# A change to a kernel

A Trainium2 kernel in raw Bass. Each change is traced through the code before it is run; then its result is given, and at the end why.

## The inputs

From the reference program:

~~~python
D_MODEL = 1024
BATCH = 1
SEQ = 512
DEPTH = 1
N_META = 16
DN_HEADS = 8
DN_HEAD_DIM = 128
DN_WIDTH = DN_HEADS * DN_HEAD_DIM
DN_CONV = 4
CHUNK = 64
SC_WIDTH = D_MODEL
SC_CONV = 3
D_FF = -(-8 * D_MODEL // (3 * 256)) * 256
EPS = 1e-6
PROJ_WIDTHS = (DN_WIDTH, DN_WIDTH, DN_WIDTH, DN_WIDTH, DN_HEADS, DN_HEADS,
               SC_WIDTH, SC_WIDTH, SC_WIDTH, D_MODEL, D_MODEL)
IN_WIDTH = sum(PROJ_WIDTHS)
kernel_name = "hybrid_gdn_shortconv_meta_block"
_drawn_inputs = setup_inputs
def setup_inputs(seed: int = 0) -> dict:
    key = jax.random.key(seed)
    ks = jax.random.split(key, 20)
    f32 = jnp.float32
    def nrm(k, shape, scale):
        return jax.random.normal(k, shape, f32) * scale
    def gain(k, shape):
        return 1.0 + 0.02 * jax.random.normal(k, shape, f32)
    dt = jnp.exp(jax.random.uniform(ks[5], (DEPTH, DN_HEADS), f32, np.log(1e-3), np.log(1e-1)))
    return {
        "x": nrm(ks[0], (BATCH, SEQ, D_MODEL), 1.0),
        "meta_tokens": nrm(ks[1], (N_META, D_MODEL), 1.0),
        "norm1": gain(ks[2], (DEPTH, D_MODEL)),
        "w_in": nrm(ks[3], (DEPTH, D_MODEL, IN_WIDTH), D_MODEL ** -0.5),
        "conv_qkv": nrm(ks[4], (DEPTH, DN_CONV, 3 * DN_WIDTH), DN_CONV ** -0.5),
        "a_log": jnp.log(jax.random.uniform(ks[6], (DEPTH, DN_HEADS), f32, 1.0, 16.0)),
        "dt_bias": dt + jnp.log(-jnp.expm1(-dt)),
        "o_norm": gain(ks[7], (DEPTH, DN_HEAD_DIM)),
        "w_dn_out": nrm(ks[8], (DEPTH, DN_WIDTH, D_MODEL), DN_WIDTH ** -0.5),
        "conv_sc": nrm(ks[9], (DEPTH, SC_CONV, SC_WIDTH), SC_CONV ** -0.5),
        "w_sc_out": nrm(ks[10], (DEPTH, SC_WIDTH, D_MODEL), SC_WIDTH ** -0.5),
        "w_o": nrm(ks[11], (DEPTH, D_MODEL, D_MODEL), D_MODEL ** -0.5),
        "norm2": gain(ks[12], (DEPTH, D_MODEL)),
        "w_gate_up": nrm(ks[13], (DEPTH, D_MODEL, 2 * D_FF), D_MODEL ** -0.5),
        "w_down": nrm(ks[14], (DEPTH, D_FF, D_MODEL), D_FF ** -0.5),
        "final_norm": gain(ks[15], (D_MODEL,)),
    }
def setup_inputs(seed=0):
    import zlib
    import numpy as np
    out = dict(_drawn_inputs(seed))
    spreads = {}
    factors = {'norm1': 2.668, 'o_norm': 28.74, 'norm2': 13.072, 'final_norm': 8.188}
    for name, (base, spread) in spreads.items():
        noise = np.random.default_rng([zlib.crc32(name.encode()), seed]).standard_normal(out[name].shape)
        drawn = base * np.exp(spread * noise) if base else spread * noise
        out[name] = __import__('jax').numpy.asarray(drawn.astype(out[name].dtype))
    for name, factor in factors.items():
        out[name] = (out[name] * factor).astype(out[name].dtype)
    return out
~~~

## The kernel

This version passes the check below. Parts that the changes do not touch are left out, as marked.

~~~python
from contextlib import ExitStack
import concourse.bass as bass
from concourse import mybir
D = 1024
T = 512
META = 16
L = META + T
HALF = L // 2
HEADS = 8
FF = 2816
KT = D // 128
FT = FF // 128
NJ = T // 128
EPS = 1e-6
LEVELS = [2, 4, 8, 16, 32, 64]
META_LEVELS = 3
BLOCKS = [(kind, h) for h in range(HEADS) for kind in ("q", "k", "v", "z", "c", "u", "b")]
BLOCKS += [(kind, m) for m in range(KT) for kind in ("gb", "sc")]
BLOCKS += [("ga", 0)] + [x for m in range(KT - 1) for x in (("ga", m + 1), ("dn", m))] + [("dn", KT - 1)]
BLOCKS += [("wo", m) for m in range(KT)]
BLOCKS += [(kind, m) for m in range(FT) for kind in ("gate", "up")]
MAIN = len(BLOCKS)
DOWN = FT * KT // 8
STREAM = MAIN + DOWN
AT = {b: n for n, b in enumerate(BLOCKS)}
WIDE = ("q", "k", "v", "c", "u")
CONV = ("q", "k", "v", "u")
STEPS = 28
PRE = 20
DELTA_FROM = 4
NORM1, NORM2, NORMF = 0, 8, 16
CQKV = 24
CSC = CQKV + 24 * 4
ONORM = CSC + 8 * 3
ALOG = ONORM + 1
DTB = ALOG + 8
NSMALL = DTB + 8
CI, CONE, CTRI, CREV, CLEV = 0, 1, 2, 3, 4
NCONST = CLEV + 1 + len(LEVELS)
GATES = [b for b in BLOCKS if b[0] in ("gb", "ga")]
DOWN_ENDS = {MAIN + (FT * m + FT - 1) // 8 + 1: m for m in range(KT)}
def conv_number(kind, h):
    return 4 * h + CONV.index(kind)
def gate_number(kind, m):
    return GATES.index((kind, m))
def hybrid_block_kernel(nc, h_t, w_stream, w_ba, small, consts, out):
    f32 = mybir.dt.float32
    f32r = mybir.dt.float32r
    ALU = mybir.AluOpType
    ACT = mybir.ActivationFunctionType
    ctx = ExitStack()
    with ctx:
        def sem(name):
            return ctx.enter_context(nc.semaphore(name))
        def sb(name, shape, dt=f32, where=ctx):
            return where.enter_context(nc.sbuf_tensor(name, shape, dt))
        bank = [ctx.enter_context(nc.psum_tensor(f"bank{i}", [128, 512], f32)) for i in range(8)]
        big = [bank[0:2], bank[2:4]]
        dbank = bank[4:8]
        cst = sb("cst", [128, NCONST, 128])
        ident, ones, tri, rev = (cst[:, c, :] for c in (CI, CONE, CTRI, CREV))
        sm = sb("sm", [128, NSMALL])
        w_raw = sb("w_raw", [128, 3, 1024])
        w_hi = sb("w_hi", [128, 2, 1024], f32r)
# ... lines 65 to 69 left out
        x_hi = sb("x_hi", [128, KT, L], f32r, mix_mem)
        x_lo = sb("x_lo", [128, KT, L], f32r, mix_mem)
        yb_hi = sb("yb_hi", [128, KT, T], f32r, mix_mem)
        yb_lo = sb("yb_lo", [128, KT, T], f32r, mix_mem)
        h_in = sb("h_in", [128, KT, L], f32, mix_mem)
        raw = sb("raw", [128, 2, 3 + L], f32, mix_mem)
        cv = sb("cv", [128, 2, L], f32, mix_mem)
# ... lines 77 to 80 left out
        qkv = sb("qkv", [128, 3, L], f32, mix_mem)
        zs = sb("zs", [128, 2, T], f32, mix_mem)
        tile4 = [128, NJ, 128]
        xt = sb("xt", [128, 2, NJ, 128], f32, mix_mem)
        xd = sb("xd", tile4, f32, mix_mem)
# ... lines 86 to 110 left out
        wba = sb("wba", [128, KT * 16], f32, mix_mem)
        wba_hi = sb("wba_hi", [128, KT, 16], f32r, mix_mem)
        wba_lo = sb("wba_lo", [128, KT, 16], f32r, mix_mem)
# ... lines 114 to 120 left out
        mkdec = sb("mkdec", [META, 128], f32, mix_mem)
        mvb = sb("mvb", [META, 128], f32, mix_mem)
        mvnew = wba[0:META, :]
        sq1, xnf = qkv, cv
        rs1 = cbuf
        mixb = h_in
        mix_mem.close()
        ffn_mem = ctx.enter_context(ExitStack())
        f_hi = sb("f_hi", [128, FT, T], f32r, ffn_mem)
# ... lines 130 to 139 left out
        const_in, small_in, ba_in = sem("const_in"), sem("small_in"), sem("ba_in")
# ... lines 141 to 144 left out
        xlo_even, q_squared, k_squared, km_sums, km_copied, k_sums, q_sums, mt_ready, u_updated, t_updated = (
            sem(n) for n in ("xlo_even", "q_squared", "k_squared", "km_sums", "km_copied", "k_sums", "q_sums", "mt_ready",
                             "u_updated", "t_updated"))
        rs1_ready, k_root, q_root, o_root = (sem(n) for n in ("rs1_ready", "k_root", "q_root", "o_root"))
# ... lines 149 to 151 left out
        block_done = sem("block_done")
        x_squared, x_sums, xn_ready, xhi_ready, xlo_ready = (
            sem(n) for n in ("x_squared", "x_sums", "xn_ready", "xhi_ready", "xlo_ready"))
        zeroed = sem("zeroed")
        wba_hi_ready, wba_ready, ba_done, eb_ready, az_ready, ln_ready, g_ready, cums_done, exps_ready, tokens_ready = (
            sem(n) for n in ("wba_hi_ready", "wba_ready", "ba_done", "eb_ready", "az_ready", "ln_ready", "g_ready",
                             "cums_done", "exps_ready", "tokens_ready"))
# ... lines 159 to 161 left out
        yb_ready, ybhi_ready, yblo_ready = sem("yb_ready"), sem("ybhi_ready"), sem("yblo_ready")
        qk_squared, v_turned, diag_ready, vb_ready, qk_sums, gc_spread = (
            sem(n) for n in ("qk_squared", "v_turned", "diag_ready", "vb_ready", "qk_sums", "gc_spread"))
        q_ready, k_ready, egc_ready, dif_ready, xd_ready = (
            sem(n) for n in ("q_ready", "k_ready", "egc_ready", "dif_ready", "xd_ready"))
# ... lines 167 to 186 left out
        def cols(ap, b, which):
            return ap.rearrange("p (g two b) -> p g two b", two=2, b=b)[:, :, which, :]
        def flat(t):
            return t[:, :, :].rearrange("p j c -> p (j c)")
        def per_chunk(t, h, first=0, n=NJ):
            return t[:, first:first + n, h].unsqueeze(2).broadcast_to([128, n, 128])
        def all_chunks(m):
            return m.unsqueeze(1).broadcast_to([128, NJ, 128])
        def wait_result_read(engine, kind, m):
            if kind in ("q", "k", "v"):
                engine.wait_ge(raw_ready, 3 * m + ("q", "k", "v").index(kind) + 1)
            elif kind in ("gb", "ga"):
                engine.wait_ge(ge_ready, gate_number(kind, m) + 1)
            else:
                engine.wait_ge({"z": zs_ready, "c": c_ready, "u": c_used, "b": yb_ready, "sc": mixb_ready, "dn": dn_gated,
                                "wo": h1_ready, "gate": tg_ready, "up": f_ready}[kind], m + 1)
        def wait_gate_used(engine, i):
            kind, m = GATES[i]
            engine.wait_ge({"gb": mixb_ready, "ga": dn_gated}[kind], m + 1)
        block = ctx.enter_context(nc.Block())
        @block.sync
        def _(sp):
            for part in range(4):
                sp.dma_start(h_in[:, 2 * part:2 * part + 2, :], h_t[:, 2 * part:2 * part + 2, :]).then_inc(h_loaded[part], 16)
            for n in range(STREAM):
                if n >= 3:
                    sp.wait_ge(wlo_ready, 2 * (n - 2))
                sp.dma_start(w_raw[:, n % 3, :], w_stream[n, :, :]).then_inc(w_in[n % 3], 16)
            for m in range(KT):
                sp.wait_ge(y_ready, m + 1)
                sp.dma_start(out[:, m, :], h1[:, m, :]).then_inc(stored, 16)
            sp.wait_ge(stored, 16 * KT)
        @block.gpsimd
        def _(pool):
            chain = [0]
            def link(ins):
                chain[0] += 1
                ins.then_inc(pool_chain, 1)
                pool.wait_ge(pool_chain, chain[0])
            def mult(to, a, b):
                return nc.gpsimd.tensor_tensor(to, a, b, ALU.mult)
            nc.gpsimd.memset(raw[:, :, 0:3], 0.0)
            nc.gpsimd.memset(eps[:, 0:1], EPS)
            nc.gpsimd.memset(eps[:, 1:2], 128 * EPS)
            nc.gpsimd.memset(mpb[:, :, :], 0.0).then_inc(zeroed, 1)
            def split_weights(n, half):
                at = slice(512 * half, 512 * half + 512)
                pool.wait_ge(whi_ready, 2 * n + half + 1)
                if n >= 2:
                    pool.wait_ge(block_done, n - 1)
                nc.gpsimd.tensor_tensor(w_lo[:, n % 2, at], w_raw[:, n % 3, at], w_hi[:, n % 2, at].bitcast(f32),
                                        ALU.subtract).then_inc(wlo_ready, 1)
            split_weights(0, 0)
            split_weights(0, 1)
            for k in range(1, KT, 2):
                pool.wait_ge(xhi_ready, k + 1)
                nc.gpsimd.tensor_tensor(x_lo[:, k, :], xnf[:, k % 2, 0:L], x_hi[:, k, :].bitcast(f32),
                                        ALU.subtract).then_inc(xlo_ready, 1)
            def delta_steps():
                for h in range(-1, HEADS):
                    for step in range(0 if h >= 0 else PRE, STEPS):
                        if step == 0:
                            pool.wait_ge(a_ready, h + 1)
                            mult(alev[:, 0, :, :], am[:, :, :], all_chunks(cst[:, CLEV + 1, :])).then_inc(alev_ready, 1)
                        if step == 1:
                            nc.gpsimd.memset(cols(flat(pb[:, 0, :, :]), LEVELS[0], 0), 0.0).then_inc(pb_cleared, 1)
                            pool.wait_ge(ma_ready, h + 1)
                            link(mult(mt[:, :], ma[:, :], cst[0:META, CLEV, 0:META]))
                            nc.gpsimd.tensor_tensor(mt[:, :], ident[0:META, 0:META], mt[:, :], ALU.subtract)
                            for l in range(META_LEVELS):
                                ins = mult(malev[:, l, :], ma[:, :], cst[0:META, CLEV + 1 + l, 0:META])
                            ins.then_inc(mt_ready, 1)
                        if step == 2:
                            mult(alev[:, 1, :, :], am[:, :, :], all_chunks(cst[:, CLEV + 2, :])).then_inc(alev_ready, 1)
                            nc.gpsimd.memset(cols(flat(pb[:, 1, :, :]), LEVELS[1], 0), 0.0).then_inc(pb_cleared, 1)
                        if step == 3:
                            pool.wait_ge(q_ready, h + 1)
                            pool.wait_ge(egc_ready, h + 1)
                            mult(flat(qdec), flat(eg), qkv[:, 0, META:L]).then_inc(qdec_ready, 1)
                        if 4 <= step <= 10 and step % 2 == 0:
                            l = (step - 4) // 2
                            pool.wait_ge(du_done, len(LEVELS) * h + l + 1)
                            nc.gpsimd.memset(cols(flat(pb[:, l % 2, :, :]), LEVELS[l + 2], 0), 0.0).then_inc(pb_cleared, 1)
                            mult(alev[:, l % 2, :, :], am[:, :, :], all_chunks(cst[:, CLEV + 3 + l, :])).then_inc(alev_ready, 1)
                        if step == 22 and h + 1 < HEADS:
                            pool.wait_ge(tokens_ready, 1)
                            if h >= 0:
                                pool.wait_ge(ds_done, (NJ - 1) * (h + 1))
                            nc.gpsimd.tensor_tensor(dg[:, :, :], all_chunks(ident), per_chunk(gc, h + 1, 1), ALU.mult)
                            nc.gpsimd.tensor_tensor(mdg[:, :], ident[0:META, 0:META],
                                                    gc[0:META, 0, h + 1:h + 2].broadcast_to([META, META]),
                                                    ALU.mult).then_inc(diag_ready, 1)
                        if step == 27 and h >= 0:
                            pool.wait_ge(oghi_ready, h + 1)
                            nc.gpsimd.tensor_tensor(og_lo[:, h, :], flat(xd), og_hi[:, h, :].bitcast(f32),
                                                    ALU.subtract).then_inc(oglo_ready, 1)
                        yield
# ... lines 284 to 316 left out
        def _(act):
            chain = [0]
            def link(ins):
                chain[0] += 1
                ins.then_inc(act_chain, 1)
                act.wait_ge(act_chain, chain[0])
            def copy(to, x):
                return nc.scalar.activation(to, x, ACT.Copy)
            def inverse_root(to, sums, scale, eps_column):
                link(nc.scalar.activation(to, sums, ACT.Ln, scale=scale, bias=eps[:, eps_column:eps_column + 1]))
                return nc.scalar.activation(to, to, ACT.Exp, scale=-0.5)
            nc.scalar.preload_act_table_set("natural_log_exp_and_others")
            act.dma_start(cst[:, :, :], consts[:, :, :]).then_inc(const_in, 16)
            act.dma_start(sm[:, :], small[:, :]).then_inc(small_in, 16)
            act.dma_start(wba[:, :], w_ba[:, :]).then_inc(ba_in, 16)
            for k in range(KT):
                act.wait_ge(h_loaded[k // 2], 16)
                if k >= 2:
                    act.wait_ge(x_sums, k - 1)
                nc.scalar.activation(sq1[:, k % 2, :], h_in[:, k, :], ACT.Square).then_inc(x_squared, 1)
            act.wait_ge(x_sums, KT)
            act.wait_ge(zeroed, 1)
# ... lines 339 to 341 left out
            def split_weights(n, half):
                at = slice(512 * half, 512 * half + 512)
                act.wait_ge(w_in[n % 3], 16 * (n // 3 + 1))
                if n >= 2:
                    act.wait_ge(block_done, n - 1)
                copy(w_hi[:, n % 2, at], w_raw[:, n % 3, at]).then_inc(whi_ready, 1)
            split_weights(0, 0)
            split_weights(0, 1)
            for k in range(KT):
                act.wait_ge(xn_ready, k + 1)
                copy(x_hi[:, k, :], xnf[:, k % 2, 0:L]).then_inc(xhi_ready, 1)
            act.wait_ge(ba_in, 16)
            copy(wba_hi[:, :, :].rearrange("p k c -> p (k c)"), wba[:, :]).then_inc(wba_hi_ready, 1)
            def token_factors():
                act.wait_ge(ba_done, 1)
                ba = dbank[0][:, 0:16 * (NJ + 1)].rearrange("p (j c) -> p j c", c=16)
                nc.scalar.activation(beta[:, :, :], ba[:, :, 0:HEADS], ACT.Exp, scale=-1.0).then_inc(eb_ready, 1)
                act.wait_ge(small_in, 16)
                nc.scalar.activation(nea[:, :], sm[:, ALOG:ALOG + HEADS], ACT.Exp).then_inc(eb_ready, 1)
                act.wait_ge(az_ready, 1)
                link(nc.scalar.activation(ga2[:, :, :], ga1[:, :, :], ACT.Abs))
                link(nc.scalar.activation(ga2[:, :, :], ga2[:, :, :], ACT.Exp, scale=-1.0))
                nc.scalar.activation(ga2[:, :, :], ga2[:, :, :], ACT.Ln, bias=1.0).then_inc(ln_ready, 1)
            def token_decays():
                act.wait_ge(cums_done, 1)
                cums = dbank[1]
                nc.scalar.activation(be[:, :, :], cums[:, 0:32].rearrange("p (j c) -> p j c", c=HEADS), ACT.Exp)
                nc.scalar.activation(erev[:, 1:, :], cums[:, 32:64].rearrange("p (j c) -> p j c", c=HEADS), ACT.Exp)
                nc.scalar.activation(etot[:, :, :], cums[:, 64:96].rearrange("p (j c) -> p j c", c=HEADS), ACT.Exp)
                nc.scalar.activation(gc[:, 1:, :], cums[:, 0:32].rearrange("p (j c) -> p j c", c=HEADS), ACT.Copy)
                nc.scalar.activation(gc[0:META, 0, :], cums[0:META, 96:104], ACT.Copy)
                nc.scalar.activation(erev[0:META, 0, :], cums[0:META, 104:112], ACT.Exp).then_inc(exps_ready, 1)
            def delta_steps():
                for h in range(-1, HEADS):
                    nxt = h + 1
                    for step in range(0 if h >= 0 else PRE, STEPS):
# ... lines 378 to 406 left out
                        if nxt < HEADS:
# ... lines 408 to 410 left out
                            if step == 21:
                                act.wait_ge(qkv_ready, 3 * nxt + 2)
                                nc.scalar.activation(sqm[:, :], qkv[:, 1, 0:META], ACT.Square)
                                nc.scalar.activation(flat(am), qkv[:, 1, META:L], ACT.Square).then_inc(k_squared, 1)
                            if step == 24:
                                act.wait_ge(k_sums, nxt + 1)
                                act.wait_ge(km_copied, nxt + 1)
                                inverse_root(sqm[:, :], sqm[:, :], 1.0, 0)
                                inverse_root(flat(am), dbank[2][:, :], 1.0, 0).then_inc(k_root, 1)
                                act.wait_ge(q_sums, nxt + 1)
                                inverse_root(flat(xd), dbank[0][:, :], 1.0, 0).then_inc(q_root, 1)
                                act.wait_ge(dif_ready, nxt + 1)
                                xtn = flat(xt[:, nxt % 2, :, :])
                                nc.scalar.activation(xtn, xtn, ACT.Exp, scale=-1.0).then_inc(xd_ready, 1)
                                nc.scalar.activation(flat(eg), dbank[1][:, :], ACT.Exp).then_inc(egc_ready, 1)
                        if h >= 0:
                            if step == 24:
                                act.wait_ge(o_done, h + 1)
                                nc.scalar.activation(flat(osq), dbank[3][:, :], ACT.Square).then_inc(o_squared, 1)
                            if step == 25:
                                act.wait_ge(o_sums, h + 1)
                                inverse_root(flat(osq), dbank[2][:, :], 1.0, 1).then_inc(o_root, 1)
                            if step == 27:
                                act.wait_ge(ogf_ready, h + 1)
# ... lines 435 to 486 left out
            def silu(kind, h):
                i = ("q", "k", "v").index(kind)
                c = conv_number(kind, h)
                act.wait_ge(conv_ready, c + 1)
                if h:
                    act.wait_ge(qdec_ready, h)
                    act.wait_ge(qk_done, h)
                nc.scalar.activation(qkv[:, i, :], cv[:, c % 2, :], ACT.Silu).then_inc(qkv_ready, 1)
            delta = delta_steps()
            for n in range(STREAM + 1):
                chores = evacuate(n - 1, *BLOCKS[n - 1]) if 1 <= n <= MAIN else iter(())
                for q in range(4):
                    if n >= DELTA_FROM:
                        next(delta, None)
                    next(chores, None)
                    if q in (1, 2) and n + 1 < STREAM:
                        split_weights(n + 1, q - 1)
                    if q == 3 and 2 <= n and n - 2 < MAIN and BLOCKS[n - 2][0] in ("q", "k", "v"):
                        silu(*BLOCKS[n - 2])
                if n == 1:
                    token_factors()
                if n == 2:
                    token_decays()
# ... lines 510 to 521 left out
        def _(dve):
            chain = [0]
            def link(ins):
                chain[0] += 1
                ins.then_inc(dve_chain, 1)
                dve.wait_ge(dve_chain, chain[0])
            def mult(to, a, b):
                return nc.vector.tensor_tensor(to, a, b, ALU.mult)
            dve.wait_ge(small_in, 16)
            link(nc.vector.tensor_scalar(on_scaled[:, :], sm[:, ONORM:ONORM + 1], float(128) ** 0.5, None, ALU.mult))
            dve.wait_ge(rs1_ready, 1)
            for k in range(KT):
                if k >= 2:
                    dve.wait_ge(xlo_ready if k % 2 else xlo_even, k // 2)
                nc.vector.scalar_tensor_tensor(xnf[:, k % 2, :], h_in[:, k, :], sm[:, NORM1 + k:NORM1 + k + 1], rs1[:, :],
                                               ALU.mult, ALU.mult).then_inc(xn_ready, 1)
                if k % 2 == 0:
                    dve.wait_ge(xhi_ready, k + 1)
                    nc.vector.tensor_tensor(x_lo[:, k, :], xnf[:, k % 2, 0:L], x_hi[:, k, :].bitcast(f32),
                                            ALU.subtract).then_inc(xlo_even, 1)
            dve.wait_ge(wba_hi_ready, 1)
            nc.vector.tensor_tensor(wba_lo[:, :, :].rearrange("p k c -> p (k c)"), wba[:, :],
                                    wba_hi[:, :, :].rearrange("p k c -> p (k c)").bitcast(f32), ALU.subtract).then_inc(wba_ready, 1)
            def token_factors():
                dve.wait_ge(ba_done, 1)
                dve.wait_ge(eb_ready, 1)
                ba = dbank[0][:, 0:16 * (NJ + 1)].rearrange("p (j c) -> p j c", c=16)
                dtb = sm[:, DTB:DTB + HEADS].unsqueeze(1).broadcast_to([128, NJ + 1, HEADS])
                nc.vector.tensor_tensor(ga1[:, :, :], ba[:, :, HEADS:16], dtb, ALU.add).then_inc(az_ready, 1)
                dve.wait_ge(eb_ready, 2)
                link(nc.vector.tensor_scalar(beta[:, :, :], beta[:, :, :], 1.0, None, ALU.add))
                link(nc.vector.reciprocal(beta[:, :, :], beta[:, :, :]))
                link(nc.vector.tensor_scalar(nea[:, :], nea[:, :], -1.0, None, ALU.mult))
                dve.wait_ge(ln_ready, 1)
                link(nc.vector.tensor_scalar(ga1[:, :, :], ga1[:, :, :], 0.0, None, ALU.max))
                link(nc.vector.tensor_tensor(ga1[:, :, :], ga1[:, :, :], ga2[:, :, :], ALU.add))
                mult(g[:, :, :], ga1[:, :, :], nea[:, :].unsqueeze(1).broadcast_to([128, NJ + 1, HEADS])).then_inc(g_ready, 1)
            def token_decays():
                dve.wait_ge(exps_ready, 1)
                mult(be[:, :, :], be[:, :, :], beta[:, 1:, :]).then_inc(tokens_ready, 1)
            def delta_steps():
                def chunks(t):
                    return t[:, :].rearrange("p (j c) -> p j c", c=128)
                mbank = dbank[2]
                for h in range(-1, HEADS):
                    nxt = h + 1
                    for step in range(0 if h >= 0 else PRE, STEPS):
# ... lines 569 to 618 left out
                                                           ALU.mult, ALU.add).then_inc(state_ready, 1)
                        if nxt < HEADS:
                            xtn = xt[:, nxt % 2, :, :]
                            if step == 24:
                                dve.wait_ge(gc_spread, nxt + 1)
                                link(nc.vector.tensor_tensor(xtn, chunks(dbank[1]), per_chunk(gc, nxt, 1), ALU.subtract))
                                nc.vector.scalar_tensor_tensor(flat(xtn), flat(xtn), -1.0, flat(xtn), ALU.mult,
                                                               ALU.max).then_inc(dif_ready, 1)
                                dve.wait_ge(k_root, nxt + 1)
                                mult(qkv[:, 1, 0:META], qkv[:, 1, 0:META], sqm[:, :])
                                mult(qkv[:, 1, META:L], qkv[:, 1, META:L], flat(am)).then_inc(k_ready, 1)
                                dve.wait_ge(q_root, nxt + 1)
                                nc.vector.scalar_tensor_tensor(qkv[:, 0, META:L], qkv[:, 0, META:L], float(128) ** -0.5, flat(xd),
                                                               ALU.mult, ALU.mult).then_inc(q_ready, 1)
                            if step == 25:
                                dve.wait_ge(xd_ready, nxt + 1)
                                dve.wait_ge(k_ready, nxt + 1)
                                mult(am[:, :, :], xtn, per_chunk(beta, nxt, 1)).then_inc(xb_ready, 1)
                                mult(xtn, xtn, all_chunks(tri)).then_inc(xt_ready, 1)
                            if step == 26:
                                dve.wait_ge(v_turned, nxt + 1)
                                mult(vb[:, :, :], chunks(dbank[0]), per_chunk(beta, nxt, 1)).then_inc(vb_ready, 1)
                        if step == 26 and h >= 0:
                            if nxt < HEADS:
                                dve.wait_ge(q_ready, nxt + 1)
                            dve.wait_ge(o_root, h + 1)
                            link(nc.vector.scalar_tensor_tensor(flat(xd), dbank[3][:, :], on_scaled[:, 0:1], flat(osq), ALU.mult,
# ... lines 646 to 724 left out
            for n in range(STREAM + 1):
# ... lines 726 to 728 left out
                        next(delta, None)
                    next(chores, None)
                next(chores, None)
                if n == 1:
                    token_factors()
                if n == 2:
                    token_decays()
# ... lines 736 to 747 left out
        def _(pe):
            def mm(o, w, x, start=True, stop=True):
                return nc.tensor.matmul(o, w, x, start=start, stop=stop)
            def products(outs, n, tile, x_h, x_l, first, last):
                wh = w_hi[:, n % 2, tile * 128:(tile + 1) * 128]
                wl = w_lo[:, n % 2, tile * 128:(tile + 1) * 128]
                for w, xs, a in ((wh, x_h, 0), (wh, x_l, 1), (wl, x_h, 2)):
                    for o, x in zip(outs, xs):
                        ins = mm(o, w, x, start=first and a == 0, stop=last and a == 2)
                return ins
            pe.wait_ge(const_in, 16)
            for k in range(KT):
                pe.wait_ge(x_squared, k + 1)
                for s in range(2):
                    ins = mm(big[0][s][:, 0:HALF], ones, sq1[:, k % 2, s * HALF:(s + 1) * HALF], start=k == 0, stop=k == KT - 1)
                ins.then_inc(x_sums, 1)
            def token_projections():
                pe.wait_ge(wba_ready, 1)
                for j in range(NJ + 1):
                    at = slice(0, 128) if j == 0 else slice(META + 128 * (j - 1), META + 128 * j)
                    o = dbank[0][:, 16 * j:16 * j + 16]
                    for k in range(KT):
                        mm(o, x_hi[:, k, at], wba_hi[:, k, :], start=k == 0, stop=False)
                        mm(o, x_hi[:, k, at], wba_lo[:, k, :], start=False, stop=False)
                        ins = mm(o, x_lo[:, k, at], wba_hi[:, k, :], start=False, stop=k == KT - 1)
                ins.then_inc(ba_done, 1)
            def token_sums():
                pe.wait_ge(g_ready, 1)
                gs = g[:, 1:, :].rearrange("p j h -> p (j h)")
                mm(dbank[1][:, 0:32], tri, gs)
                mm(dbank[1][:, 32:64], rev, gs)
                mm(dbank[1][:, 64:96], ones, gs)
                mm(dbank[1][0:META, 96:104], tri[0:META, 0:META], g[0:META, 0, :])
                mm(dbank[1][0:META, 104:112], rev[0:META, 0:META], g[0:META, 0, :]).then_inc(cums_done, 1)
            def delta_steps():
# ... lines 783 to 787 left out
                for h in range(-1, HEADS):
                    nxt = h + 1
                    for step in range(0 if h >= 0 else PRE, STEPS):
# ... lines 791 to 893 left out
                        if nxt < HEADS:
                            if step == 21:
                                if h < 0:
                                    pe.wait_ge(tokens_ready, 1)
                                pe.wait_ge(q_squared, nxt + 1)
                                mm(dbank[0][:, :], ones, flat(xd)).then_inc(q_sums, 1)
                            if step == 24:
                                pe.wait_ge(diag_ready, nxt + 1)
                                pe.wait_ge(km_copied, nxt + 1)
                                if h >= 0:
                                    pe.wait_ge(vn_ready, NJ * (h + 1))
                                mm(dbank[1][:, :], ones, flat(dg)).then_inc(gc_spread, 1)
                        if step == 25 and h >= 0:
                            pe.wait_ge(o_squared, h + 1)
                            if nxt < HEADS:
                                pe.wait_ge(k_root, nxt + 1)
                            mm(dbank[2][:, :], ones, flat(osq)).then_inc(o_sums, 1)
                        if step == 26 and nxt < HEADS:
                            pe.wait_ge(q_root, nxt + 1)
                            pe.wait_ge(qkv_ready, 3 * nxt + 3)
                            for j in range(NJ):
# ... lines 915 to 918 left out
            for n, (kind, m) in enumerate(BLOCKS):
                x_h, x_l = {"sc": (yb_hi, yb_lo), "dn": (og_hi, og_lo), "wo": (yb_hi, yb_lo), "gate": (og_hi, og_lo),
                            "up": (og_hi, og_lo)}.get(kind, (x_hi, x_lo))
                if n >= 2:
                    wait_result_read(pe, *BLOCKS[n - 2])
                if kind == "sc":
                    pe.wait_ge(yblo_ready, KT)
                if kind == "dn":
                    pe.wait_ge(oglo_ready, KT)
                if kind == "wo":
                    pe.wait_ge(yblo_ready, 2 * KT)
                if kind in WIDE:
                    parts = [slice(0, HALF), slice(HALF, L)]
                    outs = [big[n % 2][s][:, 0:HALF] for s in range(2)]
# ... lines 933 to 936 left out
                for k in range(KT):
                    if k % 4 == 0:
                        pe.wait_ge(wlo_ready, 2 * n + k // 4 + 1)
                    if n == 0:
                        pe.wait_ge(xlo_ready if k % 2 else xlo_even, k // 2 + 1)
                    if kind == "gate" and m == 0:
                        pe.wait_ge(hnlo_ready, k + 1)
                    ins = products(outs, n, k, [x_h[:, k, s] for s in parts], [x_l[:, k, s] for s in parts], k == 0, k == KT - 1)
                    if k == KT - 1:
                        ins.then_inc(block_done, 1)
                    if k % 2 and n >= DELTA_FROM:
                        next(delta, None)
                if n == 0:
                    token_projections()
                if n == 1:
                    token_sums()
                if kind == "gate" and m == 0:
                    pe.wait_ge(sqa_ready, KT)
                    mm(dbank[0][:, :], ones, sqa[:, :]).then_inc(h_sums, 1)
            for d in range(DOWN):
                n = MAIN + d
# ... lines 958 to 975 left out
def kernel(x, meta_tokens, norm1, w_in, conv_qkv, a_log, dt_bias, o_norm, w_dn_out, conv_sc, w_sc_out, w_o, norm2,
# ... lines 977 to 980 left out
    def tiles(w):
        w = np.asarray(w)
        return w.reshape(w.shape[0] // 128, 128, w.shape[1] // 128, 128).transpose(2, 1, 0, 3).reshape(
            w.shape[1] // 128, 128, w.shape[0])
    def vector(v):
        return np.asarray(v).reshape(-1, 128).T
# ... lines 987 to 990 left out
    mats = {k: tiles(win[:, start[k]:start[k] + D]) for k in names if k != "ba"}
    gu = np.asarray(w_gate_up[0])
    mats |= {"sc": tiles(w_sc_out[0]), "dn": tiles(w_dn_out[0]), "wo": tiles(w_o[0]),
             "gate": tiles(gu[:, :FF]), "up": tiles(gu[:, FF:])}
# ... lines 995 to 997 left out
    w_ba = win[:, start["ba"]:start["ba"] + 16].reshape(KT, 128, 16).transpose(1, 0, 2).reshape(128, KT * 16)
# ... lines 999 to 1001 left out
    small = np.concatenate([vector(norm1[0]), vector(norm2[0]), vector(final_norm), cq, cs, vector(o_norm[0]),
                            np.broadcast_to(np.asarray(a_log[0]), (128, HEADS)),
                            np.broadcast_to(np.asarray(dt_bias[0]), (128, HEADS))], axis=1)
    r = np.arange(128)
    row, col = r[:, None], r[None, :]
    consts = [row == col, (row == col) | True, row <= col, row > col]
    for b in [1] + LEVELS:
        consts.append((row // (2 * b) == col // (2 * b)) & (row // b % 2 == 1) & (col // b % 2 == 0))
    consts = np.stack(consts, axis=1).astype(np.float32)
# ... lines 1011 to 1013 left out
    args = [nc.dram_tensor(k, a.shape, mybir.dt.from_np(a.dtype), kind="ExternalInput").ap() for k, a in arrays.items()]
    out = nc.dram_tensor("out", (128, KT, T), mybir.dt.float32, kind="ExternalOutput").ap()
# ... lines 1016 to 1019 left out
~~~

## The check

Each version is built for the chip and then run in the instruction-level simulator with its race detector on. The run must end, and the outputs must be finite and agree with the reference within bounds. A version can fail by a data race, a semaphore race, a deadlock, NaN or inf, wrong values, a read of memory that it has not written, or a refusal by the build. The simulator fills memory that was never written with NaN and refuses most reads of bytes that still belong to an earlier tile.

## Change 1, to the kernel above

~~~diff
--- before.py
+++ after.py
@@ -35,8 +35,9 @@
 ALOG = ONORM + 1
 DTB = ALOG + 8
 NSMALL = DTB + 8
-CI, CONE, CTRI, CREV, CLEV = 0, 1, 2, 3, 4
+CI, CTRI, CREV, CLEV = 0, 1, 2, 3
 NCONST = CLEV + 1 + len(LEVELS)
+EXP_LN_FROM = [("c", h) for h in range(HEADS)] + [("wo", 0)]
 GATES = [b for b in BLOCKS if b[0] in ("gb", "ga")]
 DOWN_ENDS = {MAIN + (FT * m + FT - 1) // 8 + 1: m for m in range(KT)}
 def conv_number(kind, h):
@@ -58,7 +59,9 @@
         big = [bank[0:2], bank[2:4]]
         dbank = bank[4:8]
         cst = sb("cst", [128, NCONST, 128])
-        ident, ones, tri, rev = (cst[:, c, :] for c in (CI, CONE, CTRI, CREV))
+        ident, tri, rev = (cst[:, c, :] for c in (CI, CTRI, CREV))
+        ones_mem = sb("ones_mem", [128, 128])
+        ones = ones_mem[:, :]
         sm = sb("sm", [128, NSMALL])
         w_raw = sb("w_raw", [128, 3, 1024])
         w_hi = sb("w_hi", [128, 2, 1024], f32r)
@@ -121,8 +124,10 @@
         mkdec = sb("mkdec", [META, 128], f32, mix_mem)
         mvb = sb("mvb", [META, 128], f32, mix_mem)
         mvnew = wba[0:META, :]
-        sq1, xnf = qkv, cv
+        sq1 = qkv
+        xnf = [cv[:, 0, :], cv[:, 1, :], qkv[:, 0, :], qkv[:, 1, :]]
         rs1 = cbuf
+        bat = xt[0:16, :, :, :].rearrange("p a j c -> p (a j c)")[:, 0:L]
         mixb = h_in
         mix_mem.close()
         ffn_mem = ctx.enter_context(ExitStack())
@@ -152,7 +157,7 @@
         block_done = sem("block_done")
         x_squared, x_sums, xn_ready, xhi_ready, xlo_ready = (
             sem(n) for n in ("x_squared", "x_sums", "xn_ready", "xhi_ready", "xlo_ready"))
-        zeroed = sem("zeroed")
+        zeroed, ones_ready, bat_done, bat_copied = (sem(n) for n in ("zeroed", "ones_ready", "bat_done", "bat_copied"))
         wba_hi_ready, wba_ready, ba_done, eb_ready, az_ready, ln_ready, g_ready, cums_done, exps_ready, tokens_ready = (
             sem(n) for n in ("wba_hi_ready", "wba_ready", "ba_done", "eb_ready", "az_ready", "ln_ready", "g_ready",
                              "cums_done", "exps_ready", "tokens_ready"))
@@ -208,7 +213,11 @@
         def _(sp):
             for part in range(4):
                 sp.dma_start(h_in[:, 2 * part:2 * part + 2, :], h_t[:, 2 * part:2 * part + 2, :]).then_inc(h_loaded[part], 16)
+            sp.dma_start(sm[:, :], small[:, :]).then_inc(small_in, 16)
             for n in range(STREAM):
+                if n == 2:
+                    sp.dma_start(wba[:, :], w_ba[:, :]).then_inc(ba_in, 16)
+                    sp.dma_start(cst[:, :, :], consts[:, :, :]).then_inc(const_in, 16)
                 if n >= 3:
                     sp.wait_ge(wlo_ready, 2 * (n - 2))
                 sp.dma_start(w_raw[:, n % 3, :], w_stream[n, :, :]).then_inc(w_in[n % 3], 16)
@@ -225,6 +234,7 @@
                 pool.wait_ge(pool_chain, chain[0])
             def mult(to, a, b):
                 return nc.gpsimd.tensor_tensor(to, a, b, ALU.mult)
+            nc.gpsimd.memset(ones, 1.0).then_inc(ones_ready, 1)
             nc.gpsimd.memset(raw[:, :, 0:3], 0.0)
             nc.gpsimd.memset(eps[:, 0:1], EPS)
             nc.gpsimd.memset(eps[:, 1:2], 128 * EPS)
@@ -240,7 +250,7 @@
             split_weights(0, 1)
             for k in range(1, KT, 2):
                 pool.wait_ge(xhi_ready, k + 1)
-                nc.gpsimd.tensor_tensor(x_lo[:, k, :], xnf[:, k % 2, 0:L], x_hi[:, k, :].bitcast(f32),
+                nc.gpsimd.tensor_tensor(x_lo[:, k, :], xnf[k % 4], x_hi[:, k, :].bitcast(f32),
                                         ALU.subtract).then_inc(xlo_ready, 1)
             def delta_steps():
                 for h in range(-1, HEADS):
@@ -326,9 +336,6 @@
                 link(nc.scalar.activation(to, sums, ACT.Ln, scale=scale, bias=eps[:, eps_column:eps_column + 1]))
                 return nc.scalar.activation(to, to, ACT.Exp, scale=-0.5)
             nc.scalar.preload_act_table_set("natural_log_exp_and_others")
-            act.dma_start(cst[:, :, :], consts[:, :, :]).then_inc(const_in, 16)
-            act.dma_start(sm[:, :], small[:, :]).then_inc(small_in, 16)
-            act.dma_start(wba[:, :], w_ba[:, :]).then_inc(ba_in, 16)
             for k in range(KT):
                 act.wait_ge(h_loaded[k // 2], 16)
                 if k >= 2:
@@ -349,7 +356,7 @@
             split_weights(0, 1)
             for k in range(KT):
                 act.wait_ge(xn_ready, k + 1)
-                copy(x_hi[:, k, :], xnf[:, k % 2, 0:L]).then_inc(xhi_ready, 1)
+                copy(x_hi[:, k, :], xnf[k % 4]).then_inc(xhi_ready, 1)
             act.wait_ge(ba_in, 16)
             copy(wba_hi[:, :, :].rearrange("p k c -> p (k c)"), wba[:, :]).then_inc(wba_hi_ready, 1)
             def token_factors():
@@ -412,13 +419,15 @@
                                 act.wait_ge(qkv_ready, 3 * nxt + 2)
                                 nc.scalar.activation(sqm[:, :], qkv[:, 1, 0:META], ACT.Square)
                                 nc.scalar.activation(flat(am), qkv[:, 1, META:L], ACT.Square).then_inc(k_squared, 1)
-                            if step == 24:
+                            if step == 22:
+                                act.wait_ge(q_sums, nxt + 1)
+                                inverse_root(flat(xd), dbank[0][:, :], 1.0, 0).then_inc(q_root, 1)
+                            if step == 23:
                                 act.wait_ge(k_sums, nxt + 1)
                                 act.wait_ge(km_copied, nxt + 1)
                                 inverse_root(sqm[:, :], sqm[:, :], 1.0, 0)
                                 inverse_root(flat(am), dbank[2][:, :], 1.0, 0).then_inc(k_root, 1)
-                                act.wait_ge(q_sums, nxt + 1)
-                                inverse_root(flat(xd), dbank[0][:, :], 1.0, 0).then_inc(q_root, 1)
+                            if step == 25:
                                 act.wait_ge(dif_ready, nxt + 1)
                                 xtn = flat(xt[:, nxt % 2, :, :])
                                 nc.scalar.activation(xtn, xtn, ACT.Exp, scale=-1.0).then_inc(xd_ready, 1)
@@ -427,7 +436,7 @@
                             if step == 24:
                                 act.wait_ge(o_done, h + 1)
                                 nc.scalar.activation(flat(osq), dbank[3][:, :], ACT.Square).then_inc(o_squared, 1)
-                            if step == 25:
+                            if step == 26:
                                 act.wait_ge(o_sums, h + 1)
                                 inverse_root(flat(osq), dbank[2][:, :], 1.0, 1).then_inc(o_root, 1)
                             if step == 27:
@@ -501,8 +510,10 @@
                     next(chores, None)
                     if q in (1, 2) and n + 1 < STREAM:
                         split_weights(n + 1, q - 1)
-                    if q == 3 and 2 <= n and n - 2 < MAIN and BLOCKS[n - 2][0] in ("q", "k", "v"):
+                    if q == 0 and 2 <= n and n - 2 < MAIN and BLOCKS[n - 2][0] in ("q", "k", "v"):
                         silu(*BLOCKS[n - 2])
+                    if q == 0 and n < MAIN and BLOCKS[n] in EXP_LN_FROM:
+                        nc.scalar.preload_act_table_set("natural_log_exp_and_others")
                 if n == 1:
                     token_factors()
                 if n == 2:
@@ -530,14 +541,15 @@
             dve.wait_ge(small_in, 16)
             link(nc.vector.tensor_scalar(on_scaled[:, :], sm[:, ONORM:ONORM + 1], float(128) ** 0.5, None, ALU.mult))
             dve.wait_ge(rs1_ready, 1)
-            for k in range(KT):
-                if k >= 2:
-                    dve.wait_ge(xlo_ready if k % 2 else xlo_even, k // 2)
-                nc.vector.scalar_tensor_tensor(xnf[:, k % 2, :], h_in[:, k, :], sm[:, NORM1 + k:NORM1 + k + 1], rs1[:, :],
-                                               ALU.mult, ALU.mult).then_inc(xn_ready, 1)
-                if k % 2 == 0:
-                    dve.wait_ge(xhi_ready, k + 1)
-                    nc.vector.tensor_tensor(x_lo[:, k, :], xnf[:, k % 2, 0:L], x_hi[:, k, :].bitcast(f32),
+            for k in range(KT + 2):
+                if k < KT:
+                    if k >= 4:
+                        dve.wait_ge(xlo_ready if k % 2 else xlo_even, k // 2 - 1)
+                    nc.vector.scalar_tensor_tensor(xnf[k % 4], h_in[:, k, :], sm[:, NORM1 + k:NORM1 + k + 1], rs1[:, :],
+                                                   ALU.mult, ALU.mult).then_inc(xn_ready, 1)
+                if k >= 2 and k % 2 == 0:
+                    dve.wait_ge(xhi_ready, k - 1)
+                    nc.vector.tensor_tensor(x_lo[:, k - 2, :], xnf[(k - 2) % 4], x_hi[:, k - 2, :].bitcast(f32),
                                             ALU.subtract).then_inc(xlo_even, 1)
             dve.wait_ge(wba_hi_ready, 1)
             nc.vector.tensor_tensor(wba_lo[:, :, :].rearrange("p k c -> p (k c)"), wba[:, :],
@@ -619,6 +631,10 @@
                                                            ALU.mult, ALU.add).then_inc(state_ready, 1)
                         if nxt < HEADS:
                             xtn = xt[:, nxt % 2, :, :]
+                            if step == 23:
+                                dve.wait_ge(q_root, nxt + 1)
+                                nc.vector.scalar_tensor_tensor(qkv[:, 0, META:L], qkv[:, 0, META:L], float(128) ** -0.5, flat(xd),
+                                                               ALU.mult, ALU.mult).then_inc(q_ready, 1)
                             if step == 24:
                                 dve.wait_ge(gc_spread, nxt + 1)
                                 link(nc.vector.tensor_tensor(xtn, chunks(dbank[1]), per_chunk(gc, nxt, 1), ALU.subtract))
@@ -627,9 +643,6 @@
                                 dve.wait_ge(k_root, nxt + 1)
                                 mult(qkv[:, 1, 0:META], qkv[:, 1, 0:META], sqm[:, :])
                                 mult(qkv[:, 1, META:L], qkv[:, 1, META:L], flat(am)).then_inc(k_ready, 1)
-                                dve.wait_ge(q_root, nxt + 1)
-                                nc.vector.scalar_tensor_tensor(qkv[:, 0, META:L], qkv[:, 0, META:L], float(128) ** -0.5, flat(xd),
-                                                               ALU.mult, ALU.mult).then_inc(q_ready, 1)
                             if step == 25:
                                 dve.wait_ge(xd_ready, nxt + 1)
                                 dve.wait_ge(k_ready, nxt + 1)
@@ -638,7 +651,7 @@
                             if step == 26:
                                 dve.wait_ge(v_turned, nxt + 1)
                                 mult(vb[:, :, :], chunks(dbank[0]), per_chunk(beta, nxt, 1)).then_inc(vb_ready, 1)
-                        if step == 26 and h >= 0:
+                        if step == 27 and h >= 0:
                             if nxt < HEADS:
                                 dve.wait_ge(q_ready, nxt + 1)
                             dve.wait_ge(o_root, h + 1)
@@ -729,6 +742,11 @@
                         next(delta, None)
                     next(chores, None)
                 next(chores, None)
+                if n == 0:
+                    dve.wait_ge(bat_done, 1)
+                    for s in range(2):
+                        ins = nc.vector.tensor_copy(bat[:, s * HALF:(s + 1) * HALF], dbank[s][0:16, 0:HALF])
+                    ins.then_inc(bat_copied, 1)
                 if n == 1:
                     token_factors()
                 if n == 2:
@@ -755,7 +773,7 @@
                     for o, x in zip(outs, xs):
                         ins = mm(o, w, x, start=first and a == 0, stop=last and a == 2)
                 return ins
-            pe.wait_ge(const_in, 16)
+            pe.wait_ge(ones_ready, 1)
             for k in range(KT):
                 pe.wait_ge(x_squared, k + 1)
                 for s in range(2):
@@ -763,13 +781,18 @@
                 ins.then_inc(x_sums, 1)
             def token_projections():
                 pe.wait_ge(wba_ready, 1)
+                for k in range(KT):
+                    for w, x, a in ((wba_hi, x_hi, 0), (wba_hi, x_lo, 1), (wba_lo, x_hi, 2)):
+                        for s in range(2):
+                            ins = mm(dbank[s][0:16, 0:HALF], w[:, k, :], x[:, k, s * HALF:(s + 1) * HALF],
+                                     start=k == 0 and a == 0, stop=k == KT - 1 and a == 2)
+                ins.then_inc(bat_done, 1)
+            def turn_token_projections():
+                pe.wait_ge(const_in, 16)
+                pe.wait_ge(bat_copied, 1)
                 for j in range(NJ + 1):
                     at = slice(0, 128) if j == 0 else slice(META + 128 * (j - 1), META + 128 * j)
-                    o = dbank[0][:, 16 * j:16 * j + 16]
-                    for k in range(KT):
-                        mm(o, x_hi[:, k, at], wba_hi[:, k, :], start=k == 0, stop=False)
-                        mm(o, x_hi[:, k, at], wba_lo[:, k, :], start=False, stop=False)
-                        ins = mm(o, x_lo[:, k, at], wba_hi[:, k, :], start=False, stop=k == KT - 1)
+                    ins = nc.tensor.transpose(dbank[2][:, 16 * j:16 * j + 16], bat[:, at], ident[0:16, 0:16])
                 ins.then_inc(ba_done, 1)
             def token_sums():
                 pe.wait_ge(g_ready, 1)
@@ -897,7 +920,7 @@
                                     pe.wait_ge(tokens_ready, 1)
                                 pe.wait_ge(q_squared, nxt + 1)
                                 mm(dbank[0][:, :], ones, flat(xd)).then_inc(q_sums, 1)
-                            if step == 24:
+                            if step == 23:
                                 pe.wait_ge(diag_ready, nxt + 1)
                                 pe.wait_ge(km_copied, nxt + 1)
                                 if h >= 0:
@@ -908,7 +931,7 @@
                             if nxt < HEADS:
                                 pe.wait_ge(k_root, nxt + 1)
                             mm(dbank[2][:, :], ones, flat(osq)).then_inc(o_sums, 1)
-                        if step == 26 and nxt < HEADS:
+                        if step == 24 and nxt < HEADS:
                             pe.wait_ge(q_root, nxt + 1)
                             pe.wait_ge(qkv_ready, 3 * nxt + 3)
                             for j in range(NJ):
@@ -921,12 +944,8 @@
                             "up": (og_hi, og_lo)}.get(kind, (x_hi, x_lo))
                 if n >= 2:
                     wait_result_read(pe, *BLOCKS[n - 2])
-                if kind == "sc":
-                    pe.wait_ge(yblo_ready, KT)
                 if kind == "dn":
                     pe.wait_ge(oglo_ready, KT)
-                if kind == "wo":
-                    pe.wait_ge(yblo_ready, 2 * KT)
                 if kind in WIDE:
                     parts = [slice(0, HALF), slice(HALF, L)]
                     outs = [big[n % 2][s][:, 0:HALF] for s in range(2)]
@@ -939,16 +958,20 @@
                         pe.wait_ge(wlo_ready, 2 * n + k // 4 + 1)
                     if n == 0:
                         pe.wait_ge(xlo_ready if k % 2 else xlo_even, k // 2 + 1)
+                    if kind in ("sc", "wo") and m == 0:
+                        pe.wait_ge(yblo_ready, (KT if kind == "wo" else 0) + k + 1)
                     if kind == "gate" and m == 0:
                         pe.wait_ge(hnlo_ready, k + 1)
                     ins = products(outs, n, k, [x_h[:, k, s] for s in parts], [x_l[:, k, s] for s in parts], k == 0, k == KT - 1)
                     if k == KT - 1:
                         ins.then_inc(block_done, 1)
+                    if n == 1 and k == 1:
+                        turn_token_projections()
                     if k % 2 and n >= DELTA_FROM:
                         next(delta, None)
                 if n == 0:
                     token_projections()
-                if n == 1:
+                if n == 2:
                     token_sums()
                 if kind == "gate" and m == 0:
                     pe.wait_ge(sqa_ready, KT)
@@ -1004,7 +1027,7 @@
                             np.broadcast_to(np.asarray(dt_bias[0]), (128, HEADS))], axis=1)
     r = np.arange(128)
     row, col = r[:, None], r[None, :]
-    consts = [row == col, (row == col) | True, row <= col, row > col]
+    consts = [row == col, row <= col, row > col]
     for b in [1] + LEVELS:
         consts.append((row // (2 * b) == col // (2 * b)) & (row // b % 2 == 1) & (col // b % 2 == 0))
     consts = np.stack(consts, axis=1).astype(np.float32)
~~~

### Trace

1. The hunks, in order.
 - Constants: `CONE` goes, `CTRI, CREV, CLEV` become 1, 2, 3, and `EXP_LN_FROM` is new. `ones_mem` replaces the constant plane.
 - `xnf` becomes four slots, two in `cv` and two in `qkv`. `bat` views 16 partitions of `xt`.
 - New semaphores are `ones_ready`, `bat_done` and `bat_copied`.
 - The `sm`, `wba` and `cst` loads move to the sync queue. Pool sets `ones`; Pool and ACT use `xnf[k % 4]`.
 - ACT delta steps: q root at 22, k root at 23, exponentials at 25, o root at 26. `silu` moves to q == 0, and a table preload is added.
 - DVE: the `xnf` loop is skewed by two, `q_ready` moves to step 23, the o product to 27, and the copy into `bat` comes at n == 0.
 - PE: it waits on `ones_ready`. The projections go to `dbank[0]` and `dbank[1]`, 16 partitions each. Transposes go to `dbank[2]` inside block 1, and `token_sums` follows block 2. Delta steps shift, and the `yblo_ready` waits become one per k.
 - Host: the all-true plane leaves `consts`.

2. Constants count: the host stacks 3 planes plus 7 level masks, 10 in all. `NCONST = CLEV + 1 + len(LEVELS)` is 3 + 1 + 6 = 10. Plane 1 is `row <= col`, which is `tri`, and plane 2 is `rev`. They agree.

3. Can PE read `ones` before it is set? `nc.gpsimd.memset(ones, 1.0).then_inc(ones_ready, 1)` stands before `pe.wait_ge(ones_ready, 1)`, and the first matmul follows. The order holds for the later uses by PE as well.

4. Moved loads. The sync queue issues `wba` and `cst` at n == 2, before its first `wlo_ready` wait at n == 3, so nothing blocks them. ACT waits `ba_in` before `wba_hi`. DVE reads `wba` after `wba_hi_ready`. PE waits `const_in` in `turn_token_projections`. Pool's printed read of `ident` at step 22 waits `tokens_ready`, which depends on that PE work. Each semaphore has one load, so a count of 16 is complete.

5. Four `xnf` slots, run by hand. At k = 0 and 1 DVE writes slots 0 and 1. At k = 2 it writes `qkv[:, 0, :]`, then waits `xhi_ready` 1 and makes `x_lo[0]`. At k = 4 it waits `xlo_even` 1, so slot 0 is free. At k = 5 it waits `xlo_ready` 1, which is Pool's `x_lo[1]`. At k = 6 it waits `xlo_even` 2, raised in trip 4; at k = 7, `xlo_ready` 2. At k = 8 only `x_lo[6]` is made, after `xhi_ready` 7. Every reuse follows both readers, since each `x_lo` waits for its `x_hi`. `sq1` also lives in `qkv[:, 0:2]`, but DVE starts after `rs1_ready`; ACT reaches the following work only after `act.wait_ge(x_sums, KT)`, when PE has read all squares. Lines 339 to 341 are left out, so the exact increment is not shown. No fault shows.

6. The new projections. `mm(dbank[s][0:16, 0:HALF], w[:, k, :], x[:, k, ...])` has a stationary of 16 columns, so its output is 16 partitions by 264 fp32, 1056 bytes, inside one bank. For each s, start falls on the first of 24 products and stop on the last. The two halves use banks 4 and 5, so neither start clears the other. `bat_done` sits on the last matmul, and the Trainium skill states that matmuls complete in program order. DVE then copies both halves to `bat`: 528 of the 1024 elements per partition of the view. The next printed use of `xt` is delta step 24, much later.

7. The turn. PE in block 1 after k == 1 waits `const_in` and `bat_copied`. Can that wait for ever? DVE reaches the copy at n == 0, before any wait on block 1, so it is met. The transposes take [16, 128] of `bat` with a 16 × 16 identity and write `dbank[2][:, 16 * j:16 * j + 16]`, j = 0 to 4, columns 0 to 79 on all 128 partitions of bank 6. The last raises `ba_done`.

8. Who reads the turned values? ACT's `token_factors` waits `ba_done`, then has `ba = dbank[0][:, 0:16 * (NJ + 1)].rearrange("p (j c) -> p j c", c=16)`. No hunk touches that line: the hunk at 356 ends with `def token_factors():` as context, and the next begins at 419. DVE's `token_factors` has the same `ba = dbank[0]...`, lying between the hunks ending at `wba_lo` and starting at the `state_ready` context. Both therefore read bank 4, while the result lies in bank 6.

9. What is in bank 4 then? The PE writes before it: the norm sums go to `big[0]`, banks 0 and 1. Blocks 0 and 1 are q and k, so their outputs go to `big`, banks 0 to 3. The projections write `dbank[0][0:16, 0:264]`. Delta on PE starts at `n >= DELTA_FROM`, 4, and ACT's `token_factors` runs at its n == 1; its printed wait is met inside PE block 1. So partitions 0 to 15, columns 0 to 79 hold untransposed projections, and partitions 16 to 127 have never had data written. Could the matmul's 32-partition quadrant fill partitions 16 to 31? The Trainium skill says bits are set on inactive partitions of a written quadrant with the data untouched, so no data arrives even there.

10. The first use is `nc.scalar.activation(beta[:, :, :], ba[:, :, 0:HEADS], ACT.Exp, scale=-1.0)`, over 128 partitions: 112 of them hold unwritten PSUM, NaN in the simulator. DVE's `ga1` addition reads columns 8 to 15 of the same places. This needs no timing: `ba_done` follows `bat_copied`, and nothing later fills bank 4.

11. The rest, briefly. PE step 24 writes `dbank[0]` after `q_root`, which follows ACT's reading of it at 22. `gc_spread` at step 23 waits `diag_ready` and `km_copied`. ACT step 25 waits `dif_ready` from DVE step 24, and PE step 25 waits `k_root` from ACT step 23. `token_sums` after block 2 waits `g_ready`, raised at DVE n == 1, and ACT waits `cums_done` at the end of n == 2; no cycle appears. `silu` at q == 0 of n = 7h + 2 comes when the previous head is at step 12, past the step-3 qdec it waits for. The per-k `yblo_ready` counts run 1 to 8 and 9 to 16; the later m follow the first block on the same queue. Parts of delta_steps, evacuate and convolve are left out.

12. Weighing: the certain fault is step 8's stale bank, met at ACT's first token instruction, before any delta work. Its first effect is a read of 112 partitions of PSUM that were never written; NaN in `beta` and `g` would follow from it, and wrong values on the first 16 partitions too. The forecast is a failure as a read of unwritten memory, with NaN on the way as the nearest alternative name.

Verdict before the run: it reads memory that it has not written, or goes out of bounds (chance of passing: 3 in 100).

### Result

The version read memory that it had not written, or went out of bounds.

~~~text
RuntimeError: Attempt to read data for psum tensor bank4 (id: 5) accessed memory that's partially uninitialized
~~~

## Trying a fix

Steps 8 to 10 found this fault: bank4 in the message is `dbank[0]`, whose partitions 16 to 127 have no data, while the transposes fill `dbank[2]`, bank 6. Both `token_factors` functions, on ACT and on DVE, must take `ba` from `dbank[2]`.

~~~diff
--- before.py
+++ after.py
@@ -362,5 +362,5 @@
             def token_factors():
                 act.wait_ge(ba_done, 1)
-                ba = dbank[0][:, 0:16 * (NJ + 1)].rearrange("p (j c) -> p j c", c=16)
+                ba = dbank[2][:, 0:16 * (NJ + 1)].rearrange("p (j c) -> p j c", c=16)
                 nc.scalar.activation(beta[:, :, :], ba[:, :, 0:HEADS], ACT.Exp, scale=-1.0).then_inc(eb_ready, 1)
                 act.wait_ge(small_in, 16)
@@ -558,5 +558,5 @@
                 dve.wait_ge(ba_done, 1)
                 dve.wait_ge(eb_ready, 1)
-                ba = dbank[0][:, 0:16 * (NJ + 1)].rearrange("p (j c) -> p j c", c=16)
+                ba = dbank[2][:, 0:16 * (NJ + 1)].rearrange("p (j c) -> p j c", c=16)
                 dtb = sm[:, DTB:DTB + HEADS].unsqueeze(1).broadcast_to([128, NJ + 1, HEADS])
                 nc.vector.tensor_tensor(ga1[:, :, :], ba[:, :, HEADS:16], dtb, ALU.add).then_inc(az_ready, 1)
~~~

The five transposes fill columns 0 to 79 of bank 6 on all 128 partitions, exactly what both views read after `ba_done`. PE waits `g_ready`, which follows both readers, before any delta step can reuse bank 6. No space or count changes. The remaining risk is a fault that the early stop hid, in the shifted delta steps or the earlier `silu`, whose surroundings are partly left out. A pass is likely. Chance of passing: 84 in 100.

The patched version passed the check.

The pass bears out that both readers of the turned projections must name the bank that the transposes write, and that nothing left out of the print hid a second fault from this check; the patched version was not run on a chip. The patch cures the fault: it adds no wait, gives up no overlap and keeps the whole change. The two edits ran together, so neither was tested alone. The try's "must take `ba` from `dbank[2]`" is too strong, for the printed lines show another place to mend, which was not run: the transposes already wait `bat_copied`, so they could write `dbank[0]`, where `ba` reads.

## Why change 1 failed

The deciding rule is the check's: most reads of memory that was never written are refused, and the ACT activation's read of `ba` here is one of them. A semaphore orders a read after a write but does not tie the two to one place, so `ba_done` could not guard the stale address. Before the change, the projections were written to `dbank[0][:, 16 * j:16 * j + 16]` on all partitions, just where `ba` reads.

A chip would be harmed too (not run): the code makes it compute `beta` and `g` from untransposed projections on partitions 0 to 15 and leftover data on the others.

The trace in hindsight. The forecast before the first run was right. Steps 7 to 10 decided it, and they hold: step 7 places the result, step 8 finds both readers left behind, and steps 9 and 10 count what those readers meet.

Step 10's "nothing later fills bank 4" holds only up to the read: PE's delta step 21 later writes `dbank[0][:, :]`, but it waits `tokens_ready`, which follows the read. Step 6's "1024 elements per partition of the view" is the width of `xt`: `bat` is cut to `0:L`, 528 elements, and the copy fills all of it. The forecast does not rest on that.

Step 5 rested partly on left-out lines, as it says of "Lines 339 to 341", and step 11 on left-out parts of `delta_steps`, `evacuate` and `convolve`. The repair touches only the two `ba` lines, so the patched version has the same code there, and its pass settles the doubts of those steps for the check, not for the chip.

To carry over. When a change moves a producer's result to another place in memory, look for every reader that names the old place, including lines between the hunks, and compare the partitions and columns written there with those read.
